# A change to a kernel

A Trainium2 kernel in Tile. Each change is traced through the code before it is run; then its result is given, and at the end why.

## The inputs

From the reference program:

~~~python
D_MODEL = 1024
BATCH = 1
SEQ = 256
DEPTH = 2
GRID_W = 64
CTX_LEN = 256
HEAD_DIM = 64
MIX_WIDTH = D_MODEL
A_HEADS = MIX_WIDTH // (2 * HEAD_DIM)
A_WIDTH = A_HEADS * HEAD_DIM
DECAY_LORA = 64
ICLR_LORA = 64
GATE_LORA = 128
B_HEADS = MIX_WIDTH // (2 * HEAD_DIM)
B_KV_HEADS = 2
WINDOW = 128
BLOCK = 128
C_HEADS = MIX_WIDTH // (2 * HEAD_DIM)
NA_KH = 8
NA_KW = 16
NA_QC = 16
NA_KC = 32
D_HEADS = MIX_WIDTH // (2 * HEAD_DIM)
D_KV_HEADS = 2
D_FF = 4 * D_MODEL
ROPE_BASE = 10000.0
NORM_EPS = 1e-6
GN_EPS = 64e-5
NEG_INF = -1e30
ATTN_SCALE = HEAD_DIM ** -0.5
N_EVEN = (DEPTH + 1) // 2
N_ODD = DEPTH // 2
A_IN = 3 * A_WIDTH + 2 * DECAY_LORA + 2 * ICLR_LORA + GATE_LORA
B_IN = (B_HEADS + 2 * B_KV_HEADS) * HEAD_DIM
C_IN = 3 * C_HEADS * HEAD_DIM
D_IN = (D_HEADS + 2 * D_KV_HEADS) * HEAD_DIM
EVEN_IN = A_IN + B_IN
ODD_IN = C_IN + D_IN
DEPTH_2 = 1
NSA_HEADS = 8
NSA_KV_GROUPS = 2
NSA_GROUP = NSA_HEADS // NSA_KV_GROUPS
NSA_HEAD_DIM = 64
ROPE_THETA = 500000.0
def setup_inputs(seed=0):
    out = dict(first_inputs(seed))
    for name, value in second_inputs(seed + 1).items():
        if name != "x":
            out[name + "_2"] = value
    return out
def setup_inputs(seed=0):
    import zlib
    import numpy as np
    out = dict(_drawn_inputs(seed))
    spreads = {}
    factors = {'a_w2': 8.0,
     'a_a0': 4.377,
     'a_gn_w': 3.195,
     'a_gn_b': 6.48,
     'b_sink': 8.0,
     'd_q_gain': 8.0,
     'd_k_gain': 8.0,
     'norm_mix_w_2': 4.207,
     'cmp_pe_k_2': 64.0,
     'cmp_pe_v_2': 64.0,
     'ret_gn_w_2': 8.0,
     'norm_ffn_w_2': 13.117,
     'ffn_conv_b_2': 26.881,
     'norm_final_w_2': 7.788,
     'c_rpb': 3.006}
    for name, (base, spread) in spreads.items():
        noise = np.random.default_rng([zlib.crc32(name.encode()), seed]).standard_normal(out[name].shape)
        drawn = base * np.exp(spread * noise) if base else spread * noise
        out[name] = jnp.asarray(drawn.astype(out[name].dtype))
    for name, factor in factors.items():
        out[name] = (out[name] * factor).astype(out[name].dtype)
    return out
~~~

## The kernel

This version passes the check below. Parts that the changes do not touch are left out, as marked.

~~~python
import math
from contextlib import ExitStack
import numpy as np
import concourse.bass as bass
import concourse.tile as tile
from concourse import mybir
from concourse._compat import with_exitstack
F32 = mybir.dt.float32
F32R = mybir.dt.float32r
AF = mybir.ActivationFunctionType
OP = mybir.AluOpType
AX = mybir.AxisListType
PSUM = bass.MemoryType.PSUM
NEG = -1e30
EPS = 1e-6
GN_EPS = 64e-5
CDEC = math.exp(-0.5)
def _const_tables():
# ... lines 19 to 49 left out
    on = (d < 16)[:, None]
# ... lines 51 to 76 left out
    ws = np.clip(qc - 8, 0, 48)
# ... lines 78 to 95 left out
_CGRP = {
    "c0": ["ident", "ones2", "hsel", "hsel2", "p_ax", "ax_cos", "ax_sin", "bandA", "bandB"],
    "c1": ["gm_f", "gm_b", "lv_f", "lv_b", "sc_f", "sc_b", "i64"],
# ... lines 99 to 101 left out
_COFF, _CSIZE = {}, {}
for _g, _names in _CGRP.items():
    _o = 0
    for _n in _names:
        _COFF[_n] = (_g, _o, _TAB[_n].shape[1])
        _o += _TAB[_n].shape[1]
    _CSIZE[_g] = _o
_PV = {}
_pvn = 0
for _n, _len in [
# ... lines 112 to 118 stand in the diff
    _PV[_n] = (_pvn, _len // 128)
    _pvn += _len // 128
_NPV = _pvn
@with_exitstack
def body(ctx: ExitStack, tc: tile.TileContext, A, out, dbg=None):
# ... lines 124 to 133 stand in the diff
        def take(name):
            b = banks[n[0] % len(banks)]
            n[0] += 1
            return psp.tile([128, 512], F32, name=name, tag=f"b{b}")
        return take
# ... lines 139 to 145 stand in the diff
    def load_const(g, pool):
        t_ = pool.tile([128, _CSIZE[g]], F32, name="cst_" + g)
        G.dma_start(t_, A["const_" + g])
# ... lines 149 to 158 stand in the diff
    neghalf = cp.tile([128, 16], F32, name="neghalf")
    G.memset(neghalf, -0.5)
    def rsqrt(x, scale, eps, n, name):
        r = sm.tile([128, n], F32, name=name, tag=f"rs{n}")
        G.tensor_scalar(r, x, scale, eps, op0=OP.mult, op1=OP.add)
# ... lines 164 to 172 stand in the diff
    def wchunk(W, r0, kt, c0, n):
        raw, _ = wraw(W, r0, kt, c0, n)
        hi = hl[0].tile([128, 1024], F32R, name="whi", tag="whi")
        lo = hl[0].tile([128, 1024], F32R, name="wlo", tag="wlo")
        tot = kt * n
        S.activation(hi[:, :tot], raw[:, :tot], AF.Copy)
        V.tensor_tensor(lo[:, :tot], raw[:, :tot], R(hi[:, :tot]), op=OP.subtract)
        r3 = lambda t_: t_[:, :tot].rearrange("p (k c) -> p k c", k=kt)
        return r3(hi), r3(lo)
    def wrows(W, r0, kt, c0, n=512):
        o = []
        for q in range(0, kt, 2):
            m = min(2, kt - q)
            h_, l_ = wchunk(W, r0 + q * 128, m, c0, n)
            o += [(h_[:, x, :], l_[:, x, :]) for x in range(m)]
        return o
    def mmW(p_, wh, wl, xh, xl, first, last):
        T.matmul(p_, wh, xh, start=first, stop=False)
        T.matmul(p_, wh, xl, start=False, stop=False)
        T.matmul(p_, wl, xh, start=False, stop=last)
    def mmX(p_, xh, xl, wh, wl, first, last):
# ... lines 194 to 200 stand in the diff
        while i < len(cols):
            take = [cols[i]]
            if i + 1 < len(cols) and cols[i + 1][0] == cols[i][0] + cols[i][1]:
                take.append(cols[i + 1])
            i += len(take)
# ... lines 206 to 212 stand in the diff
            for h in range(nh):
                a = lo_t + h * step
                for k0, (wh, wl) in chs:
                    o = 0
                    for (cc, w, tag), p_ in zip(take, pts):
                        for k in range(ks):
                            mmW(p_[:w, a - lo_t:a - lo_t + step], wh[:, k, o:o + w], wl[:, k, o:o + w],
                                xh[:, k0 + k, a:a + step], xl[:, k0 + k, a:a + step], k0 + k == 0, k0 + k == kt - 1)
                        o += w
            for (cc, w, tag), p_ in zip(take, pts):
                evac(tag, p_)
    def split(dst_h, dst_l, src):
        S.activation(dst_h, src, AF.Copy)
        V.tensor_tensor(dst_l, src, R(dst_h), op=OP.subtract)
    adaT = [cp.tile([128, 48, 2], F32, name=f"adaT{l}") for l in range(2)]
    sT = cp.tile([128, 8, 32], F32, name="sT")
    G.memset(sT, 0.0)
    for i, n in enumerate(("c", "c_ctx")):
        th = sm.tile([128, 8], F32, name="sth", tag="sth", bufs=1)
        S.activation(th, vec(n), AF.Tanh, scale=0.5)
# ... lines 233 to 242 stand in the diff
        r = sm.tile([128, 512], F32, name="adar", tag="junk4", bufs=1)
        S.activation(r, p_, AF.Copy)
        q_ = B_A("psA2")
        for b in range(4):
            T.transpose(q_[:, b * 128:(b + 1) * 128], r[:, b * 128:(b + 1) * 128], ident)
        a_ = sm.tile([128, 4, 2], F32, name="adas", tag="adas", bufs=2)
        V.tensor_reduce(a_, q_.rearrange("p (b g r) -> p b r g", b=4, g=4)[:, :, 0:2, :], axis=AX.X, op=OP.add)
        o, _w = _PV["b_ada"]
# ... lines 251 to 312 stand in the diff
        opened.append(cm)
        return cm, cm.__enter__()
    def cpool(*cms):
        for cm in cms:
            opened.remove(cm)
            cm.__exit__(None, None, None)
    def close_all():
# ... lines 320 to 349 stand in the diff
    lora = mix.tile([128, 3, 512], F32, name="lora")
    rkv = {}
    def pT_of(j):
        if j >= 12:
            return lora[:, j - 12, :]
        if j not in rkv:
            rkv[j] = mix.tile([128, 512], F32, name=f"rkv{j}", tag="rkv"[j // 4] + "T", bufs=4)
        return rkv[j]
    s3 = lambda ap: ap.rearrange("p (s t) -> p s t", s=2)
    def evac_a(j, p_):
        d_ = pT_of(j)
        S.activation(d_, p_, AF.Identity, scale=c0m[:, j:j + 1])
        V.scalar_tensor_tensor(s3(d_)[:, :, 1:256], s3(p_)[:, :, 0:255], vec("a_mu_prev", j, 1), s3(d_)[:, :, 1:256],
                               op0=OP.mult, op1=OP.add)
        V.scalar_tensor_tensor(s3(d_)[:, :, 0:255], s3(p_)[:, :, 1:256], vec("a_mu_next", j, 1), s3(d_)[:, :, 0:255],
                               op0=OP.mult, op1=OP.add)
        if j == 12:
            S.activation(d_, d_, AF.Tanh)
# ... lines 368 to 376 stand in the diff
        b_ = pool.tile([128, 256], F32, name="ropeb", tag="ropeb", bufs=2)
        V.tensor_tensor(b_, p_[:, :256], cst[sname], op=OP.mult)
        V.tensor_tensor(x, x, cst[cname], op=OP.mult)
        V.tensor_tensor(x, x, b_, op=OP.add)
    def v_rows(dst, src, n):
        p_ = B_P("psV")
        for i in range(n):
            T.transpose(p_[:, i * 128:(i + 1) * 128], src[:, i * 128:(i + 1) * 128], ident)
        S.activation(dst, p_[:, :n * 128].rearrange("p (i f) -> p i f", i=n), AF.Copy)
# ... lines 386 to 388 left out
    def evac_b(tag, p_):
        nm, t = tag
        if nm == "q":
            S.activation(qB[:, t, :], p_, AF.Copy, scale=0.125)
            rope_T(sm, qB[:, t, 256:512], "p_ax", "ax_cos", "ax_sin")
        elif nm == "k":
            S.activation(kB[:, 0, :], p_, AF.Copy)
            rope_T(sm, kB[:, 0, 256:512], "p_ax", "ax_cos", "ax_sin")
            swap_halves(kB[:, 1, :], kB[:, 0, :])
        else:
            v_ = sm.tile([128, 512], F32, name="vtmp", tag="junk4", bufs=1)
# ... lines 400 to 407 stand in the diff
        for pr in range(2):
            hs = heads[2 * pr:2 * pr + 2]
            pts, nm = [], sm.tile([128, 2], F32, name="nm", tag="nm")
            for x, hd in enumerate(hs):
                p_ = B_S("psS")
                pts.append(p_)
                for kap, o in kf(hd):
                    T.matmul(p_[:, o:o + kap.shape[-1]], qf(hd), kap, start=True, stop=flip is None)
                if flip is not None:
                    ap, o, n = flip(hd)
                    T.matmul(p_[:, o:o + n], cst["flip"], ap, start=False, stop=True)
                if bias is not None:
                    for ap, o, n in bias(hd):
# ... lines 421 to 428 left out
            for x, hd in enumerate(hs):
                sc = 1.0 if rq is None else rq(hs)[:, x:x + 1]
                S.activation(P[:, x, :], pts[x][:, :nk], AF.Exp, bias=nm[:, x:x + 1], scale=sc,
                             accum_out=sums[:, x:x + 1])
# ... lines 433 to 454 left out
        V.tensor_tensor(dst_l, ov, R(dst_h), op=OP.subtract)
    moB = [mob.tile([128, 4, 512], F32R, name=n) for n in ("moBh", "moBl")]
    nsink = cp.tile([128, 8], F32, name="nsink")
    G.dma_start(nsink, bass.AP(tensor=A["b_sink"].tensor, offset=A["b_sink"].offset, ap=[[0, 128], [1, 8]]))
    V.tensor_scalar(nsink, nsink, -1.0, None, op0=OP.mult)
    def b_attn():
        for seq in (0, 1):
            for i in range(2):
                for g in range(2):
                    tok = seq * 256 + i * 128
                    heads = [4 * g + x for x in range(4)]
                    qf = lambda hd: qB[64 * (hd % 2):64 * (hd % 2) + 64, hd // 2, tok:tok + 128]
                    def kf(hd):
                        t_ = kB[64 * (hd % 2):64 * (hd % 2) + 64, 0 if hd % 2 == g else 1, :]
                        return [(t_[:, 0:256], 0)] if seq == 0 else [(t_, 0)]
                    vf = lambda hd, j: vBn[:, j, g * 64:g * 64 + 64]
                    bias = None
                    if seq:
                        m_ = cst["bandA"] if i == 0 else cst["bandB"]
                        o = 256 + 128 if i == 0 else 256
                        bias = lambda hd: [(m_, o, 128)]
                    attn4(at, heads, qf, kf, vf, 512 if seq else 256,
                          moB[0][:, 2 * g:2 * g + 2, tok:tok + 128], moB[1][:, 2 * g:2 * g + 2, tok:tok + 128],
                          sink=lambda hs: nsink[:, hs[0]:hs[0] + 2], bias=bias)
# ... lines 479 to 490 stand in the diff
    hw0 = mix.tile([128, 8], F32, name="hw0")
    ha0 = mix.tile([128, 8], F32, name="ha0")
    hka = mix.tile([128, 4], F32, name="hka")
    hkb = mix.tile([128, 4], F32, name="hkb")
    V.tensor_scalar(hw0, vec("a_w0"), 0.5, None, op0=OP.mult)
    V.tensor_scalar(ha0, vec("a_a0"), 0.5, None, op0=OP.mult)
    V.tensor_scalar(hka, vec("a_k_a"), 0.5, None, op0=OP.mult)
# ... lines 498 to 500 left out
    def kappa(t):
        kk = kkt[t] = mix.tile([128, 512], F32, name=f"kk{t}", tag="kk", bufs=2)
        S.activation(kk, pT_of(4 + t), AF.Identity, scale=vec("a_k_k", t, 1))
        sq = rw.tile([128, 512], F32, name="sq", tag="sqk")
        V.tensor_tensor(sq, kk, kk, op=OP.mult)
# ... lines 506 to 512 left out
        p_ = B_PREP("psr")
# ... lines 514 to 517 left out
        p_ = B_PREP("psr")
        T.matmul(p_, cst["hsel2"][0:2, :], rnT, start=True, stop=True)
        V.tensor_tensor(kk, kk, p_, op=OP.mult)
# ... lines 521 to 524 left out
    for t_ in S0s:
# ... lines 526 to 530 left out
    for t_ in TPs + SPs:
# ... lines 532 to 536 left out
    def rwkv_par(n, t, d, s):
# ... lines 538 to 548 left out
        S.activation(sg, pw, AF.Tanh, scale=0.5, bias=hw0[:, col:col + 1])
        G.tensor_scalar(sg, sg, 1.0, 1.0, op0=OP.mult, op1=OP.add)
# ... lines 551 to 556 left out
        S.activation(E1, cs, AF.Exp, scale=-hc)
        lam = tl([128, 4], "lam", f"lam{y}")
        G.tensor_copy(lam, c4(E1)[:, :, 63 if d == 0 else 0])
        G.tensor_tensor(sg, cs, sg, op=OP.subtract)
        S.activation(sg, sg, AF.Exp, scale=-hc)
        S.activation(cs, cs, AF.Exp, scale=hc)
# ... lines 563 to 565 left out
        S.activation(ic, pa, AF.Tanh, scale=0.5, bias=ha0[:, col:col + 1])
# ... lines 567 to 574 left out
        G.tensor_scalar(b_, b_, 0.5, 0.0, op0=OP.mult, op1=OP.add)
# ... lines 576 to 604 left out
        p_ = pp("pbk")
# ... lines 606 to 612 left out
        p_ = pp("pkv")
# ... lines 614 to 637 left out
        G.tensor_tensor(f4(Sx), f4(GA), lvb(0), op=OP.mult)
# ... lines 639 to 675 left out
        a, s0 = (1, 0) if d == 0 else (0, 1)
# ... lines 677 to 680 left out
    def rwkv_rec(n, t, d, s, st):
# ... lines 682 to 684 left out
        order = [0, 1, 2, 3] if d == 0 else [3, 2, 1, 0]
# ... lines 686 to 703 left out
        for e in range(2):
            src = yp[0:64].rearrange("p (c e) h x -> p c e (h x)", e=2)[:, :, e, :]
            dst = yN[HF[e], 2 * s:2 * s + 2, :]
            if d == 0:
                S.activation(dst, src, AF.Copy)
            else:
                V.tensor_tensor(dst, dst, src, op=OP.add)
    def rwkv_out(t):
        y3 = yNt[t].rearrange("p i (h x) -> p (i h) x", h=2)
        yf = yNt[t].rearrange("p i x -> p (i x)")
        mu = sm.tile([128, 8], F32, name="mu", tag="mu")
        V.tensor_reduce(mu, y3, axis=AX.X, op=OP.add)
        V.tensor_scalar(mu, mu, 1.0 / 64, None, op0=OP.mult)
        V.tensor_tensor(y3, y3, mu[:, :, None].to_broadcast([128, 8, 64]), op=OP.subtract)
        sq = rw.tile([128, 512], F32, name="sqy", tag="sq")
        S.activation(sq, yf, AF.Square)
        va = sm.tile([128, 8], F32, name="va", tag="va")
# ... lines 721 to 733 stand in the diff
    moA = [mob.tile([128, 4, 512], F32R, name=n) for n in ("moAh", "moAl")]
    later = [(0, j) for j in range(4, 12)] + [(1, j) for j in range(12)]
    n = 0
    for t in range(4):
        if t == 0:
            kappa(0)
        for s in range(2):
            for d in range(2):
# ... lines 742 to 744 left out
                for a in later[len(later) * (n - 1) // 16:len(later) * n // 16]:
                    ada_chunk(*a)
# ... lines 747 to 751 left out
    cpool(cm_rw, cm_mix)
    if dbg == "mix0":
        for t in range(8):
            m_ = (moA if t < 4 else moB)[0]
            nc.sync.dma_start(out[0, 128 * (t % 2):128 * (t % 2) + 128, (t // 2) * 256:(t // 2) * 256 + 256],
                              R(m_[:, t % 4, 256:512]))
# ... lines 758 to 782 stand in the diff
        S.activation(hh, r_, AF.Square)
        G.tensor_tensor(r_, r_, r_, op=OP.mult)
        V.tensor_tensor(hl_, r_, R(hh), op=OP.subtract)
# ... lines 786 to 805 stand in the diff
        hl_ = ff.tile([128, 4, n], F32R, name="hlo", tag="hlo", bufs=2)
        gemm_T(A["w_ff1"][l], [(b * 512 + j * 128, 128, j) for j in range(4)], uh, ul,
               lambda j, p_: ff1_evac(ff, hh[:, j, :], hl_[:, j, :], p_[:, :n], n), halves=halves, toks=(0, n))
        return hh, hl_
    nxt = ff1_block(0, 0, 512, 2)
    for b in range(8):
# ... lines 812 to 814 left out
        ws = [wrows(A["w_ff2"][0], b * 512, 4, ch * 512) for ch in range(2)]
        for i in range(4):
            for ch in range(2):
                p_ = B_F2("pf2")
                for k in range(4):
                    mmX(p_, hh[:, k, i * 128:(i + 1) * 128], hlo[:, k, i * 128:(i + 1) * 128], *ws[ch][k], k == 0,
                        k == 3)
                a_ = acc[:, i, ch * 512:(ch + 1) * 512]
                if b == 0:
                    S.activation(a_, p_, AF.Copy)
                else:
# ... lines 826 to 836 stand in the diff
            nc.sync.dma_start(out[0, i * 128:(i + 1) * 128, :], h[2 + i])
        close_all()
        return
    cpool(cm_un)
    cm_mo, mop = opool("mo1", side="left")
    cm_mx, mx = opool("mx1", side="left")
    cm_at, at = opool("at1", side="right")
# ... lines 844 to 851 left out
    W_in = A["w_in_odd"][0]
    def rows_gemm(W, c0, n, tiles, evac):
        ws = wrows(W, 0, 8, c0, n)
# ... lines 855 to 859 left out
    gemm_T(W_in, [(512 + t * 128, 128, t) for t in range(4)], uh, ul, lambda t, p_: S.activation(kC[:, t, :], p_, AF.Copy),
           halves=2)
# ... lines 862 to 868 left out
    def c_attn(i, g):
# ... lines 870 to 877 left out
        half = lambda hd: slice(64 * (hd % 2), 64 * (hd % 2) + 64)
# ... lines 879 to 886 left out
    def evac_qd(t, p_):
# ... lines 888 to 890 left out
        s_ = B_P("pssq")
# ... lines 892 to 895 left out
    def evac_kvd(tag, p_):
# ... lines 897 to 904 left out
        s_ = B_P("pssk")
# ... lines 906 to 922 left out
    r_ = rsqrt(ssq.rearrange("p i x -> p (i x)"), 1.0, 64 * EPS, 16, "rq")
    V.tensor_copy(rqd.rearrange("p i x -> p (i x)"), r_)
    for i in range(2):
        for g in range(2):
            ts_ = slice(i * 128, (i + 1) * 128)
            half = lambda hd: slice(64 * (hd % 2), 64 * (hd % 2) + 64)
            attn4(at, [4 * g + x for x in range(4)], lambda hd: qD[half(hd), hd // 2, ts_],
                  lambda hd: [(kD[half(hd), 0 if hd % 2 == g else 1, :], 0)],
# ... lines 931 to 933 left out
    cpool(cm_at, cm_mx)
    cpool(cm_u)
    cm_u, up = opool("u2", side="right")
    cm_un, un = opool("un2", side="right")
# ... lines 938 to 951 stand in the diff
    nxt = ff1_block(1, 0, 256, 2)
    pacc = [[B_F4("pf4") for ch in range(2)] for i in range(2)]
    for b in range(8):
# ... lines 955 to 957 left out
        ws = [wrows(A["w_ff2"][1], b * 512, 4, ch * 512) for ch in range(2)]
        for i in range(2):
            for ch in range(2):
                for k in range(4):
                    mmX(pacc[i][ch], hh[:, k, tok(i)], hlo[:, k, tok(i)], *ws[ch][k], b == 0 and k == 0,
                        b == 7 and k == 3)
            if b == 7:
                post_norm_add(un, hx[i], pacc[i], grf, f"pf1{i}")
    cpool(cm_ff)
    if dbg == "x1":
        for i in range(2):
            nc.sync.dma_start(out[0, i * 128:(i + 1) * 128, :], hx[i])
# ... lines 970 to 977 stand in the diff
    oTh = ss_.tile([128, 4, 256], F32R, name="oTh")
    oTl = ss_.tile([128, 4, 256], F32R, name="oTl")
    cm_ns, ns = opool("ns", side="left")
    cm_at, at = opool("at2", side="right")
    W_in = A["w_in_2"][0]
# ... lines 983 to 987 left out
    G.memset(XC, 0.0)
# ... lines 989 to 1018 left out
        p_ = B_D("psg")
# ... lines 1020 to 1037 left out
    V.tensor_scalar(hq, hq, 0.044715, 1.0, op0=OP.mult, op1=OP.add)
    V.tensor_tensor(hq, hq, hx_, op=OP.mult)
    S.activation(hq, hq, AF.Tanh, scale=math.sqrt(2.0 / math.pi))
    V.scalar_tensor_tensor(hq, hq, 1.0, hx_, op0=OP.add, op1=OP.mult)
# ... lines 1042 to 1064 left out
    def n_attn(i):
# ... lines 1066 to 1075 left out
        V.tensor_reduce(mx_, Pc, axis=AX.X, op=OP.max)
# ... lines 1077 to 1079 left out
        V.tensor_reduce(su, Pc, axis=AX.X, op=OP.add)
# ... lines 1081 to 1088 left out
        for g in range(2):
            o_ = B_O("psO")
            for pr in range(2):
# ... lines 1092 to 1096 left out
                pts = []
                for x, hd in enumerate(hs):
# ... lines 1099 to 1103 left out
                    dg = pts[x][:, :, nk - 128:nk]
# ... lines 1105 to 1117 left out
                for x, hd in enumerate(hs):
                    tr = B_P("psP")
                    n_ = 0
# ... lines 1121 to 1126 left out
                    n_ = 0
                    for w in range(2):
                        for j in range(nt):
                            T.matmul(o_[64 * x:64 * x + 64, pr * 128:(pr + 1) * 128], vN[:, w, j, g * 64:g * 64 + 64],
                                     PT[:, n_ * 128:(n_ + 1) * 128], start=False, stop=w == 1 and j == nt - 1,
                                     skip_group_check=True)
# ... lines 1133 to 1142 left out
    V.tensor_scalar(hg, vec("ret_gn_w_2"), 0.5, None, op0=OP.mult)
# ... lines 1144 to 1148 left out
    for ch in range(2):
# ... lines 1150 to 1175 left out
    for hd in range(4):
        q_, k_ = qk[:, 0, hd, :], qk[:, 1, hd, :]
        PT = r2.tile([128, 2, 256], F32, name="PTr", tag="PTr", bufs=2)
        p_ = B_S("psSr")
# ... lines 1180 to 1184 left out
        p_ = B_P("pso")
# ... lines 1186 to 1192 left out
        V.tensor_reduce(mv, p3, axis=AX.X, op=OP.add)
        V.tensor_scalar(mv, mv, 1.0 / 256, None, op0=OP.mult)
        va = sm.tile([128, 2], F32, name="var", tag="nm")
        for i in range(2):
            o = oN[i][:, hd * 256:(hd + 1) * 256]
            V.tensor_scalar(o, p3[:, i, :], mv[:, i:i + 1], None, op0=OP.subtract)
            junk = sm.tile([128, 1024], mybir.dt.bfloat16, name="junk", tag="junk4", bufs=1)
# ... lines 1200 to 1204 left out
        p_ = B_S("psT")
        for e in range(2):
            for i in range(2):
                T.transpose(p_[:, e * 256 + i * 128:e * 256 + i * 128 + 128],
                            oN[i][:, hd * 256 + e * 128:hd * 256 + e * 128 + 128], ident)
        o_ = r2.tile([128, 512], F32, name="orr", tag="orr", bufs=2)
        V.tensor_tensor(o_, p_, sgr[:, 2 * hd:2 * hd + 2, :].rearrange("p a t -> p (a t)"), op=OP.mult)
        split(orh[:, 2 * hd:2 * hd + 2, :].rearrange("p a t -> p (a t)"),
              orl[:, 2 * hd:2 * hd + 2, :].rearrange("p a t -> p (a t)"), o_)
# ... lines 1214 to 1216 left out
    def evac_yb(j, p_):
        t_ = r2.tile([128, 256], F32, name="yb", tag="yb", bufs=2)
        V.tensor_tensor(t_, p_[:, :256], gm[:, j, :], op=OP.mult)
        V.tensor_tensor(t_, t_, accv(j), op=OP.add)
        split(mgh[:, j, :], mgl[:, j, :], t_)
    gemm_T(A["w_ret_branch_2"][0], [(j * 128, 128, j) for j in range(8)], orh, orl, evac_yb, toks=(0, 256))
    cpool(cm_r2, cm_u)
# ... lines 1224 to 1239 stand in the diff
        w_ = lambda j: vec("ffn_conv_w_2", j * 44 + c, 1)
        S.activation(dst, p_, AF.Identity, scale=w_(2), bias=vec("ffn_conv_b_2", c, 1))
        V.scalar_tensor_tensor(dst[:, 1:], p_[:, 0:255], w_(1), dst[:, 1:], op0=OP.mult, op1=OP.add)
        V.scalar_tensor_tensor(dst[:, 2:], p_[:, 0:254], w_(0), dst[:, 2:], op0=OP.mult, op1=OP.add)
    def up_pair(j0, hh, hlo, o):
        wg, wv = [[wchunk(W_up, k0 * 128, 4, c, 256) for k0 in (0, 4)] for c in (j0 * 128, 2816 + j0 * 128)]
        for j in range(2):
            p_ = B_D("psU")
            for q, w in enumerate((wg, wv)):
                for k in range(8):
                    wh, wl = w[k // 4]
                    mmW(p_[:, q * 256:(q + 1) * 256], wh[:, k % 4, j * 128:(j + 1) * 128],
                        wl[:, k % 4, j * 128:(j + 1) * 128], uh[:, k, :], ul[:, k, :], k == 0, k == 7)
# ... lines 1253 to 1268 left out
    for b in range(6):
# ... lines 1270 to 1273 left out
        ws = [wrows(W_dn, b * 512, nk, ch * 512) for ch in range(2)]
        for i in range(2):
            for ch in range(2):
                for k in range(nk):
                    mmX(pacc[i][ch], hh[:, k, tok(i)], hlo[:, k, tok(i)], *ws[ch][k], b == 0 and k == 0,
                        b == 5 and k == nk - 1)
    for i in range(2):
# ... lines 1281 to 1294 stand in the diff
        np.concatenate([np.asarray(inputs[n]).reshape(-1, 128).T if n not in ("d_q_gain", "d_k_gain")
                        else np.concatenate([np.asarray(inputs[n])] * 2, 1).reshape(-1, 128).T
                        for n in _PV], axis=1))
# ... lines 1298 to 1300 left out
def kernel(**inputs):
# ... lines 1302 to 1305 left out
    aps = {n: nc.dram_tensor(f"in_{n}_dram", a.shape, mybir.dt.from_np(a.dtype), kind="ExternalInput").ap()
# ... lines 1307 to 1312 left out
~~~

## The check

Each version is built for the chip and then run in the instruction-level simulator with its race detector on. The run must end, and the outputs must be finite and agree with the reference within bounds. A version can fail by a data race, a semaphore race, a deadlock, NaN or inf, wrong values, a read of memory that it has not written, or a refusal by the build. The simulator fills memory that was never written with NaN and refuses most reads of bytes that still belong to an earlier tile. Tile gives a tile its slot at its first write; tiles of one tag take their slots in the order in which the code first writes them, while other ready work may be reordered; a deadlock over slots is found when the kernel is built.

## Change 1, to the kernel above

~~~diff
--- before.py
+++ after.py
@@ -112,7 +112,7 @@
     ("b_ada", 2 * 6144), ("g_pre_mix", 2048), ("g_post_mix", 2048), ("g_pre_ff", 2048), ("g_post_ff", 2048),
     ("a_mu_prev", 1920), ("a_mu_next", 1920), ("a_w0", 1024), ("a_a0", 1024), ("a_k_k", 512), ("a_k_a", 512),
     ("a_r_k", 512), ("a_gn_w", 512), ("a_gn_b", 512), ("d_q_gain", 128), ("d_k_gain", 128),
-    ("norm_mix_w_2", 1024), ("norm_ffn_w_2", 1024), ("ret_gn_w_2", 1024),
+    ("ret_gn_w_2", 1024),
     ("ffn_conv_w_2", 3 * 5632), ("ffn_conv_b_2", 5632), ("c", 1024), ("c_ctx", 1024),
     ("cmp_pe_k_2", 2048), ("cmp_pe_v_2", 2048),
 ]:
@@ -124,10 +124,8 @@
     nc = tc.nc
     V, S, G, T = nc.vector, nc.scalar, nc.gpsimd, nc.tensor
     R = lambda ap: ap.bitcast(F32)
-    RAW = 3
     cp = ctx.enter_context(tc.tile_pool(name="cp", bufs=1))
     sm = ctx.enter_context(tc.tile_pool(name="sm", bufs=4))
-    rawp = ctx.enter_context(tc.tile_pool(name="rawp", bufs=RAW))
     psp = ctx.enter_context(tc.tile_pool(name="psp", bufs=1, space=PSUM))
     def ring(*banks):
         n = [0]
@@ -139,7 +137,8 @@
     B_D = ring(0, 1)
     B_S, B_P, B_O = ring(2, 3, 4), ring(5, 6), ring(7)
     B_N, B_A = ring(6, 7), ring(7)
-    B_O0, B_O1 = ring(0, 1, 2, 3), ring(4, 5)
+    B_O0, B_O1 = ring(0, 1, 2, 4), ring(5, 3)
+    B_6, B_H = ring(0, 1, 2, 3, 4, 5), ring(0, 1, 2, 3)
     B_F2, B_F4 = ring(2, 3, 4, 5), ring(2, 3, 4, 5)
     B_PREP, B_INV, B_REC = ring(0, 1, 2), (ring(3), ring(4), ring(5)), ring(6)
     cst = {}
@@ -149,10 +148,10 @@
         for n in _CGRP[g]:
             _, o, w = _COFF[n]
             cst[n] = t_[:, o:o + w]
+    pv = cp.tile([128, _NPV], F32, name="pv")
+    G.dma_start(pv, A["pvec"])
     load_const("c0", cp)
     ident = cst["ident"]
-    pv = cp.tile([128, _NPV], F32, name="pv")
-    G.dma_start(pv, A["pvec"])
     def vec(n, i=0, k=None):
         o, w = _PV[n]
         return pv[:, o + i:o + (w if k is None else i + k)]
@@ -164,9 +163,9 @@
         y = sm.tile([128, n], F32, name=name + "y", tag=f"rsy{n}")
         G.tensor_tensor(y, r, neghalf[:, :n], op=OP.pow)
         return y
-    hl = [None]
+    hl = [None, 3]
     def wraw(W, r0, kt, c0, n, name="raw"):
-        t_ = rawp.tile([128, 1024], F32, name=name, tag="raw")
+        t_ = hl[0].tile([128, 1024], F32, name=name, tag="raw", bufs=hl[1])
         v_ = t_[:, :kt * n].rearrange("p (k c) -> p k c", k=kt)
         nc.sync.dma_start(v_, W[r0:r0 + kt * 128, c0:c0 + n].rearrange("(k p) c -> p k c", p=128))
         return t_, v_
@@ -194,7 +193,7 @@
         T.matmul(p_, xh, wh, start=first, stop=False)
         T.matmul(p_, xh, wl, start=False, stop=False)
         T.matmul(p_, xl, wh, start=False, stop=last)
-    def gemm_T(W, cols, xh, xl, evac, halves=0, toks=(0, 512), kt=8, bank=None):
+    def gemm_T(W, cols, xh, xl, evac, halves=0, toks=(0, 512), kt=8):
         lo_t, hi_t = toks
         i = 0
         grp = 0
@@ -206,7 +205,7 @@
             n = sum(c[1] for c in take)
             ks = kt if kt * n <= 1024 else kt // 2
             chs = [(k0, wchunk(W, k0 * 128, ks, take[0][0], n)) for k0 in range(0, kt, ks)]
-            pts = [(bank or B_D)("psT") for _ in take]
+            pts = [(B_H if grp < halves else B_D)("psT") for _ in take]
             nh = 2 if grp < halves else 1
             grp += 1
             step = (hi_t - lo_t) // nh
@@ -233,10 +232,15 @@
         t2 = sm.tile([128, 8], F32, name="sth2", tag="sth2", bufs=1)
         V.scalar_tensor_tensor(t2, th, 1.0, vec(n), op0=OP.add, op1=OP.mult)
         V.tensor_scalar(sT[:, :, i], t2, 0.5, None, op0=OP.mult)
-    def ada_chunk(l, j):
+    def ada_chunk(l, j, pool=None):
         p_ = B_A("psA")
         for q in range(4):
-            _, w = wraw(A["w_ada"][l], q * 256, 2, j * 512, 512, name="wada")
+            if pool is None:
+                _, w = wraw(A["w_ada"][l], q * 256, 2, j * 512, 512, name="wada")
+            else:
+                w = pool.tile([128, 1024], F32, name="wada", tag="wada", bufs=4).rearrange("p (k c) -> p k c", k=2)
+                nc.sync.dma_start(w, A["w_ada"][l][q * 256:q * 256 + 256, j * 512:j * 512 + 512]
+                            .rearrange("(k p) c -> p k c", p=128))
             for k in range(2):
                 g = (2 * q + k) % 4
                 T.matmul(p_[32 * g:32 * g + 32, :], sT[:, 2 * q + k, :], w[:, k, :], start=q < 2, stop=q >= 2)
@@ -251,62 +255,78 @@
         o += l * 48 + j * 4
         V.tensor_tensor(adaT[l][:, 4 * j:4 * j + 4, :], a_, pv[:, o:o + 4][:, :, None].to_broadcast([128, 4, 2]),
                         op=OP.add)
-    def gain_vec(gname, l, part, who, name):
-        t_ = cp.tile([128, 8], F32, name=name)
-        V.scalar_tensor_tensor(t_, adaT[l][:, 8 * part:8 * part + 8, who], 1.0, vec(gname, 8 * l, 8), op0=OP.add,
-                               op1=OP.mult)
+    def gain_vec(gname, l, part, who, name, o=0, n=8):
+        t_ = cp.tile([128, n], F32, name=name)
+        V.scalar_tensor_tensor(t_, adaT[l][:, 8 * part + o:8 * part + o + n, who], 1.0, vec(gname, 8 * l + o, n),
+                               op0=OP.add, op1=OP.mult)
         return t_
-    def shift_vec(l, part, who):
-        return adaT[l][:, 8 * part:8 * part + 8, who]
-    def bcast_rows(pool, tvec, name, tag):
+    def bcast_rows(pool, tvec, name, tag, scale=1.0):
         o = pool.tile([128, 1024], F32, name=name, tag=tag)
         for h in range(2):
             p_ = B_N("psB")
             for j in range(4):
                 T.transpose(p_[:, j * 128:(j + 1) * 128], tvec[:, 4 * h + j:4 * h + j + 1].to_broadcast([128, 128]),
                             ident)
-            S.activation(o[:, h * 512:(h + 1) * 512], p_, AF.Copy)
+            S.activation(o[:, h * 512:(h + 1) * 512], p_, AF.Copy, scale=scale)
         return o
-    def gate_rows(pool, l, part, gname, who, name, tag="grow"):
+    def gain_rows(pool, gname, l, part, who, name, tag):
+        t_ = sm.tile([128, 8], F32, name="gt_" + name, tag="gt", bufs=2)
+        V.scalar_tensor_tensor(t_, adaT[l][:, 8 * part:8 * part + 8, who], 1.0, vec(gname, 8 * l, 8), op0=OP.add,
+                               op1=OP.mult)
+        return bcast_rows(pool, t_, "gr_" + name, tag)
+    def gate_rows(pool, l, part, gname, who, name, tag):
         t_ = sm.tile([128, 8], F32, name="gt_" + name, tag="gt", bufs=2)
         V.tensor_tensor(t_, adaT[l][:, 8 * part:8 * part + 8, who], vec(gname, 8 * l, 8), op=OP.mult)
-        return bcast_rows(pool, t_, "gr_" + name, tag)
-    def rstd_of(pieces, width, name):
+        return bcast_rows(pool, t_, "gr_" + name, tag, 32.0)
+    def shift_rows(l, part, who, name):
+        t_ = sm.tile([128, 8], F32, name="st_" + name, tag="gt", bufs=2)
+        V.tensor_copy(t_, adaT[l][:, 8 * part:8 * part + 8, who])
+        p_ = B_N("psSh")
+        T.transpose(p_[0:8, 0:128], t_, ident)
+        o = sm.tile([8, 128], F32, name="s8_" + name, tag=f"s8{who}", bufs=1)
+        V.tensor_copy(o, p_[0:8, 0:128])
+        return o
+    def rstd_of(pieces, name):
         ss = sm.tile([128, 2], F32, name="ss" + name, tag="ss")
         for i, ap in enumerate(pieces):
             junk = sm.tile([128, 1024], mybir.dt.bfloat16, name="junk", tag="junk4", bufs=1)
-            S.activation(junk[:, :ap.shape[-1]], ap, AF.Square, accum_out=ss[:, i:i + 1])
-        if len(pieces) == 2:
-            s1 = sm.tile([128, 1], F32, name="s1" + name, tag="s1")
-            G.tensor_tensor(s1, ss[:, 0:1], ss[:, 1:2], op=OP.add)
-        else:
-            s1 = ss[:, 0:1]
-        return rsqrt(s1, 1.0 / width, EPS, 1, "r" + name)
-    def norm_T(pool, h, gs, sh, uh, ul, name):
-        r = rstd_of([h], 1024, name)
-        xn = pool.tile([128, 1024], F32, name="xn" + name, tag="xn")
-        V.tensor_scalar(xn, h, r, None, op0=OP.mult)
-        u = pool.tile([128, 8, 128], F32, name="u" + name, tag="u")
+            S.activation(junk[:, :512], ap, AF.Square, accum_out=ss[:, i:i + 1])
+        q = sm.tile([128, 1], F32, name="q" + name, tag="rs1")
+        G.tensor_scalar(q, ss[:, 0:1], ss[:, 1:2], 1024 * EPS, op0=OP.add, op1=OP.add)
+        r = sm.tile([128, 1], F32, name="r" + name, tag="rsy1")
+        G.tensor_tensor(r, q, neghalf[:, :1], op=OP.pow)
+        return r
+    HS = (slice(0, 512), slice(512, 1024))
+    def diag_of(r, name):
+        d = sm.tile([128, 128], F32, name="dg" + name, tag="dg", bufs=2)
+        V.tensor_scalar(d, ident, r, 32.0, op0=OP.mult, op1=OP.mult)
+        return d
+    def norm_T(pool, h, grow, s8, uh, ul, name):
+        r = rstd_of([h[:, x] for x in HS], name)
+        gx = pool.tile([128, 1024], F32, name="gx" + name, tag="gx")
+        for x in HS:
+            V.tensor_tensor(gx[:, x], h[:, x], grow[:, x], op=OP.mult)
+        d = diag_of(r, name)
         for half in range(2):
             p_ = B_N("psN")
+            if s8 is not None:
+                for j in range(4):
+                    f = 4 * half + j
+                    T.matmul(p_[:, j * 128:(j + 1) * 128], s8, ident[0:8, f:f + 1].to_broadcast([8, 128]),
+                             start=j == 0, stop=False, skip_group_check=True)
             for j in range(4):
                 f = 4 * half + j
-                T.transpose(p_[:, j * 128:(j + 1) * 128], xn[:, f * 128:(f + 1) * 128], ident)
-            for j in range(4):
-                f = 4 * half + j
-                if sh is None:
-                    V.tensor_scalar(u[:, f, :], p_[:, j * 128:(j + 1) * 128], gs[:, f:f + 1], None, op0=OP.mult)
-                else:
-                    V.tensor_scalar(u[:, f, :], p_[:, j * 128:(j + 1) * 128], gs[:, f:f + 1], sh[:, f:f + 1],
-                                    op0=OP.mult, op1=OP.add)
-        split(uh, ul, u)
+                T.matmul(p_[:, j * 128:(j + 1) * 128], gx[:, f * 128:(f + 1) * 128], d, start=s8 is None, stop=True,
+                         skip_group_check=True)
+            fs = slice(4 * half, 4 * half + 4)
+            split(uh[:, fs, :], ul[:, fs, :], p_.rearrange("p (f t) -> p f t", f=4))
     def post_norm_add(pool, h, o_parts, grow, name):
-        r = rstd_of(o_parts, 1024, name)
+        r = rstd_of(o_parts, name)
         t_ = pool.tile([128, 1024], F32, name="pn" + name, tag="xn")
-        for i, ap in enumerate(o_parts):
-            s_ = slice(i * 512, (i + 1) * 512)
-            V.scalar_tensor_tensor(t_[:, s_], ap, r, grow[:, s_], op0=OP.mult, op1=OP.mult)
-            V.tensor_tensor(h[:, s_], h[:, s_], t_[:, s_], op=OP.add)
+        for x, ap in zip(HS, o_parts):
+            V.tensor_tensor(t_[:, x], ap, grow[:, x], op=OP.mult)
+        for x in HS:
+            V.scalar_tensor_tensor(h[:, x], t_[:, x], r, h[:, x], op0=OP.mult, op1=OP.add)
     opened = []
     def opool(name, bufs=1, side=None):
         cm = tc.tile_pool(name=name, bufs=bufs, side=side)
@@ -320,30 +340,48 @@
         cpool(*opened[::-1])
     LAT, CTX = 0, 1
     cm_mob, mob = opool("mob", side="left")
+    cm_hl, hl[0] = opool("hl0", bufs=2, side="left")
+    hl[1] = 3
     cm_mix, mix = opool("mixB", side="left")
     cm_u, up = opool("u0", bufs=1, side="left")
-    cm_hl, hl[0] = opool("hl0", bufs=2, side="right")
     cm_un, un = opool("un0", bufs=2, side="right")
     def hsrc(i):
         src = A["ctx"] if i < 2 else A["x"]
         return src[0, (i % 2) * 128:(i % 2) * 128 + 128, :]
-    h0 = []
+    tok = lambda i: slice(i * 128, (i + 1) * 128)
+    xT = un.tile([128, 8, 512], F32, name="xT", tag="xT", bufs=1)
     for i in range(4):
-        t_ = un.tile([128, 1024], F32, name=f"hin{i}", tag="hin")
-        nc.sync.dma_start(t_, hsrc(i))
-        h0.append(t_)
-    for j in range(4):
-        ada_chunk(0, j)
+        h_ = un.tile([128, 1024], F32, name=f"hin{i}", tag="hin", bufs=3)
+        nc.sync.dma_start(h_, hsrc(i))
+        d = diag_of(rstd_of([h_[:, x] for x in HS], f"a{i}"), f"a{i}")
+        for half in range(2):
+            p_ = B_6("psN")
+            for j in range(4):
+                f = 4 * half + j
+                T.matmul(p_[:, j * 128:(j + 1) * 128], h_[:, f * 128:(f + 1) * 128], d, start=True, stop=True)
+            o_ = xT[:, 4 * half:4 * half + 4, tok(i)]
+            pv_ = p_.rearrange("p (f t) -> p f t", f=4)
+            if half:
+                V.tensor_copy(o_, pv_)
+            else:
+                S.activation(o_, pv_, AF.Copy)
     uh = up.tile([128, 8, 512], F32R, name="uh", tag="uh")
     ul = up.tile([128, 8, 512], F32R, name="ul", tag="ul")
-    gs = {w: gain_vec("g_pre_mix", 0, 1, w, f"gs0{w}") for w in (LAT, CTX)}
-    for i in range(4):
-        w = CTX if i < 2 else LAT
-        norm_T(un, h0[i], gs[w], shift_vec(0, 0, w), uh[:, :, i * 128:(i + 1) * 128], ul[:, :, i * 128:(i + 1) * 128],
-               f"a{i}")
-    cpool(cm_un)
-    cm_attB, attB = opool("attB", side="left")
-    cm_at, at = opool("at0", side="right")
+    def modulated(kh):
+        gs = {w: gain_vec("g_pre_mix", 0, 1, w, f"gs0{w}{kh}", 4 * kh, 4) for w in (LAT, CTX)}
+        for j in range(4):
+            f = 4 * kh + j
+            u_ = un.tile([128, 512], F32, name="u_", tag="u_")
+            for w in (CTX, LAT):
+                c_ = slice(256 * (1 - w), 256 * (1 - w) + 256)
+                if (j + w) % 2:
+                    S.activation(u_[:, c_], xT[:, f, c_], AF.Identity, scale=gs[w][:, j:j + 1],
+                                 bias=adaT[0][:, f, w:w + 1])
+                else:
+                    V.tensor_scalar(u_[:, c_], xT[:, f, c_], gs[w][:, j:j + 1], adaT[0][:, f, w:w + 1], op0=OP.mult,
+                                    op1=OP.add)
+            S.activation(uh[:, f, :], u_, AF.Copy)
+            (G if j == 1 else V).tensor_tensor(ul[:, f, :], u_, R(uh[:, f, :]), op=OP.subtract)
     c0m = cp.tile([128, 15], F32, name="c0m")
     V.tensor_tensor(c0m, vec("a_mu_prev"), vec("a_mu_next"), op=OP.add)
     V.tensor_scalar(c0m, c0m, -1.0, 1.0, op0=OP.mult, op1=OP.add)
@@ -368,9 +406,6 @@
         if j == 14:
             S.activation(d_, d_, AF.Tanh, scale=0.5)
             V.tensor_scalar(d_, d_, 0.5, 0.5, op0=OP.mult, op1=OP.add)
-    qB = attB.tile([128, 4, 512], F32, name="qB")
-    kB = attB.tile([128, 2, 512], F32, name="kB")
-    vBn = attB.tile([128, 4, 128], F32, name="vBn")
     def rope_T(pool, x, pname, cname, sname):
         p_ = B_P("psR")
         T.matmul(p_[:, :256], cst[pname], x, start=True, stop=True)
@@ -400,8 +435,33 @@
             S.activation(v_, p_, AF.Copy)
             v_rows(vBn, v_, 4)
     W_in = A["w_in_even"][0]
-    gemm_T(W_in, [(1920 + t * 128, 128, ("q", t)) for t in range(4)] + [(2432, 128, ("k", 0)), (2560, 128, ("v", 0))],
-           uh, ul, evac_b, halves=1)
+    pts = {}
+    groups = ((2432, (("k", 0), ("v", 0))), (1920, (("q", 0), ("q", 1))), (2176, (("q", 2), ("q", 3))))
+    ada_chunk(0, 0, un)
+    ada_chunk(0, 2, un)
+    for kh in range(2):
+        modulated(kh)
+        ws = [wchunk(W_in, kh * 512, 4, c0, 256) for c0, _ in groups[:2]]
+        if kh == 0:
+            ada_chunk(0, 1, un)
+            ada_chunk(0, 3, un)
+        for pr, (c0, tags) in enumerate(groups):
+            wh, wl = ws[pr] if pr < 2 else wchunk(W_in, kh * 512, 4, c0, 256)
+            for x in range(2):
+                if kh == 0:
+                    pts[pr, x] = B_6("psT")
+                for k in range(4):
+                    mmW(pts[pr, x], wh[:, k, x * 128:(x + 1) * 128], wl[:, k, x * 128:(x + 1) * 128],
+                        uh[:, 4 * kh + k, :], ul[:, 4 * kh + k, :], kh + k == 0, kh == 1 and k == 3)
+    cpool(cm_un)
+    cm_attB, attB = opool("attB", side="left")
+    cm_at, at = opool("at0", side="right")
+    qB = attB.tile([128, 4, 512], F32, name="qB")
+    kB = attB.tile([128, 2, 512], F32, name="kB")
+    vBn = attB.tile([128, 4, 128], F32, name="vBn")
+    for pr in range(3):
+        for x in range(2):
+            evac_b(groups[pr][1][x], pts[pr, x])
     def attn4(pool, heads, qf, kf, vf, nk, dst_h, dst_l, sink=None, bias=None, rq=None, flip=None):
         nt = nk // 128
         o_ = B_O("psO")
@@ -479,12 +539,12 @@
     b_attn()
     proj_a = lambda js: gemm_T(W_in, [(j * 128, 128, j) for j in js], uh, ul, evac_a)
     proj_a((12, 13, 14) + tuple(x * 4 + t for t in range(4) for x in range(3)))
-    cpool(cm_at, cm_attB, cm_u, cm_hl)
+    cpool(cm_at, cm_attB, cm_u)
     cm_rw, rw = opool("rw", side="right")
-    load_const("c1", mix)
-    W2 = mix.tile([128, 512], F32, name="W2")
-    A2 = mix.tile([128, 512], F32, name="A2")
-    G2 = mix.tile([128, 512], F32, name="G2")
+    load_const("c1", rw)
+    W2 = rw.tile([128, 512], F32, name="W2")
+    A2 = rw.tile([128, 512], F32, name="A2")
+    G2 = rw.tile([128, 512], F32, name="G2")
     G.dma_start(W2, A["a_w2"][0].rearrange("d l c -> (d l) c"))
     G.dma_start(A2, A["a_a2"][0].rearrange("d l c -> (d l) c"))
     G.dma_start(G2, A["a_g2"][0])
@@ -721,13 +781,13 @@
         V.tensor_reduce(va, sq.rearrange("p (h x) -> p h x", h=8), axis=AX.X, op=OP.add)
         rs = rsqrt(va, 1.0 / 64, GN_EPS, 8, "gn")
         V.tensor_tensor(y3, y3, rs[:, :, None].to_broadcast([128, 8, 64]), op=OP.mult)
-        p_ = B_PREP("pyt")
+        p_ = B_A("pyt")
         for i in range(4):
             T.transpose(p_[:, i * 128:(i + 1) * 128], yNt[t][:, i, :], ident)
         o_ = rw.tile([128, 512], F32, name="ya", tag="sq")
         S.activation(o_, p_, AF.Identity, scale=vec("a_gn_w", t, 1), bias=vec("a_gn_b", t, 1))
         V.tensor_tensor(o_, o_, bvt[t], op=OP.add)
-        g_ = B_PREP("pg")
+        g_ = B_A("pg")
         T.matmul(g_, G2[:, t * 128:(t + 1) * 128], sgl, start=True, stop=True)
         V.tensor_tensor(o_, o_, g_, op=OP.mult)
         split(moA[0][:, t, :], moA[1][:, t, :], o_)
@@ -758,25 +818,27 @@
         close_all()
         return
     cm_res, res = opool("res", side="right")
-    cm_hl, hl[0] = opool("hl1", bufs=6, side="right")
+    cm_res, res = opool("res", side="right")
     cm_u, up = opool("u1", side="right")
     cm_un, un = opool("un1", side="right")
     h = [res.tile([128, 1024], F32, name=f"h{i}", tag=f"h{i}") for i in range(4)]
     for i in range(4):
         G.dma_start(h[i], hsrc(i))
-    def proj_rows(W, x_of, tiles, done):
-        first = {}
-        for ch in range(2):
-            ws = wrows(W, 0, 8, ch * 512)
+    def proj_rows(W, x_of, tiles, done, order=(0, 1, 2, 3), between=None):
+        ps = {i: B_O0("pso") for i in tiles}
+        for n_, q in enumerate(order):
+            wh, wl = wchunk(W, q * 256, 2, 0, 512)
             for i in tiles:
-                p_ = (B_O0 if ch == 0 else B_O1)("pso")
-                for k in range(8):
-                    xh_, xl_ = x_of(k, i)
-                    mmX(p_, xh_, xl_, ws[k][0], ws[k][1], k == 0, k == 7)
-                if ch == 0:
-                    first[i] = p_
-                else:
-                    done(i, [first[i], p_])
+                for k in range(2):
+                    mmX(ps[i], *x_of(2 * q + k, i), wh[:, k, :], wl[:, k, :], n_ + k == 0, n_ == 3 and k == 1)
+        if between is not None:
+            between()
+        ws = wrows(W, 0, 8, 512)
+        for i in tiles:
+            p_ = B_O1("pso")
+            for k in range(8):
+                mmX(p_, *x_of(k, i), *ws[k], k == 0, k == 7)
+            done(i, [ps[i], p_])
     def ff1_evac(pool, hh, hl_, p_, n):
         r_ = pool.tile([128, n], F32, name="ffr", tag="ffr", bufs=2)
         S.activation(r_, p_, AF.Relu)
@@ -786,20 +848,25 @@
     def new_u():
         return (up.tile([128, 8, 512], F32R, name="uh", tag="uh"), up.tile([128, 8, 512], F32R, name="ul", tag="ul"))
     who = lambda i: CTX if i < 2 else LAT
-    gr = {w: gate_rows(un, 0, 2, "g_post_mix", w, f"m0{w}", tag=f"grow{w}") for w in (CTX, LAT)}
-    gs = {w: gain_vec("g_pre_ff", 0, 4, w, f"gs1{w}") for w in (LAT, CTX)}
+    gr = {w: gate_rows(un, 0, 2, "g_post_mix", w, f"m0{w}", f"grow{w}") for w in (CTX, LAT)}
+    gn = {w: gain_rows(un, "g_pre_ff", 0, 4, w, f"n0{w}", f"gain{w}") for w in (CTX, LAT)}
+    s8 = {w: shift_rows(0, 3, w, f"n0{w}") for w in (CTX, LAT)}
     uh, ul = new_u()
     def after_mix0(i, parts):
         post_norm_add(un, h[i], parts, gr[who(i)], f"pm0{i}")
-        norm_T(un, h[i], gs[who(i)], shift_vec(0, 3, who(i)), uh[:, :, i * 128:(i + 1) * 128],
-               ul[:, :, i * 128:(i + 1) * 128], f"f0{i}")
+        norm_T(un, h[i], gn[who(i)], s8[who(i)], uh[:, :, tok(i)], ul[:, :, tok(i)], f"f0{i}")
     def x_mix0(k, i):
         m_ = moA if k < 4 else moB
         return [m_[q][:, k % 4, i * 128:(i + 1) * 128] for q in range(2)]
-    proj_rows(A["w_out"][0], x_mix0, range(4), after_mix0)
-    cpool(cm_mob)
+    def more_weights():
+        cm_hx[0], hl[0] = opool("hlx", bufs=4, side="left")
+    cm_hx = [None]
+    proj_rows(A["w_out"][0], x_mix0, range(4), after_mix0, (2, 3, 0, 1), more_weights)
+    cpool(cm_hx[0], cm_hl, cm_mob)
+    cm_hl, hl[0] = opool("hl1", bufs=5, side="left")
+    hl[1] = 4
     cm_ff, ff = opool("ff0", side="left")
-    gr = {w: gate_rows(un, 0, 5, "g_post_ff", w, f"f0{w}", tag=f"grow{w}") for w in (CTX, LAT)}
+    gr = {w: gate_rows(un, 0, 5, "g_post_ff", w, f"f0{w}", f"grow{w}") for w in (CTX, LAT)}
     acc = ff.tile([128, 4, 1024], F32, name="acc")
     def ff1_block(l, b, n, halves):
         hh = ff.tile([128, 4, n], F32R, name="hh", tag="hh", bufs=2)
@@ -826,11 +893,11 @@
                     V.tensor_tensor(a_, a_, p_, op=OP.add)
             if b == 7:
                 post_norm_add(un, h[i], [acc[:, i, 0:512], acc[:, i, 512:1024]], gr[who(i)], f"pf0{i}")
-    gs = {w: gain_vec("g_pre_mix", 1, 1, w, f"gs2{w}") for w in (LAT, CTX)}
+    gn = {w: gain_rows(un, "g_pre_mix", 1, 1, w, f"n1{w}", f"gain{w}") for w in (CTX, LAT)}
+    s8 = {w: shift_rows(1, 0, w, f"n1{w}") for w in (CTX, LAT)}
     uh, ul = new_u()
     for i in range(4):
-        norm_T(un, h[i], gs[who(i)], shift_vec(1, 0, who(i)), uh[:, :, i * 128:(i + 1) * 128],
-               ul[:, :, i * 128:(i + 1) * 128], f"m1{i}")
+        norm_T(un, h[i], gn[who(i)], s8[who(i)], uh[:, :, tok(i)], ul[:, :, tok(i)], f"m1{i}")
     cpool(cm_ff)
     if dbg == "u1_lat":
         for i in range(2):
@@ -938,14 +1005,15 @@
     def new_u2():
         return (up.tile([128, 8, 256], F32R, name="uh", tag="uh"), up.tile([128, 8, 256], F32R, name="ul", tag="ul"))
     hx = h[2:4]
-    grm = gate_rows(un, 1, 2, "g_post_mix", LAT, "m1", tag="grow0")
-    grf = gate_rows(un, 1, 5, "g_post_ff", LAT, "f1", tag="grow1")
-    gsf = gain_vec("g_pre_ff", 1, 4, LAT, "gsf1")
+    grm = gate_rows(un, 1, 2, "g_post_mix", LAT, "m1", "grow0")
+    grf = gate_rows(un, 1, 5, "g_post_ff", LAT, "f1", "grow1")
+    gnf = gain_rows(un, "g_pre_ff", 1, 4, LAT, "n1f", "gain0")
+    s8f = shift_rows(1, 3, LAT, "n1f")
     uh, ul = new_u2()
     tok = lambda i: slice(i * 128, (i + 1) * 128)
     def after_mix1(i, parts):
         post_norm_add(un, hx[i], parts, grm, f"pm1{i}")
-        norm_T(un, hx[i], gsf, shift_vec(1, 3, LAT), uh[:, :, tok(i)], ul[:, :, tok(i)], f"f1{i}")
+        norm_T(un, hx[i], gnf, s8f, uh[:, :, tok(i)], ul[:, :, tok(i)], f"f1{i}")
     proj_rows(A["w_out"][1], lambda k, i: (moh[:, k, tok(i)], mol[:, k, tok(i)]), range(2), after_mix1)
     cpool(cm_mo)
     cm_ff, ff = opool("ff1", side="left")
@@ -970,8 +1038,13 @@
         close_all()
         return
     uh, ul = new_u2()
+    def drow(pool, n, name, tag):
+        t_ = pool.tile([128, 1024], F32, name=name, tag=tag)
+        G.dma_start(t_, bass.AP(tensor=A[n].tensor, offset=A[n].offset, ap=[[0, 128], [1, 1024]]))
+        return t_
+    gns = drow(res, "norm_mix_w_2", "gns", "h0")
     for i in range(2):
-        norm_T(un, hx[i], vec("norm_mix_w_2"), None, uh[:, :, tok(i)], ul[:, :, tok(i)], f"s0{i}")
+        norm_T(un, hx[i], gns, None, uh[:, :, tok(i)], ul[:, :, tok(i)], f"s0{i}")
     cpool(cm_un)
     cm_ss, ss_ = opool("ss", side="left")
     load_const("c3", ss_)
@@ -1224,16 +1297,15 @@
     cm_u, up = opool("u3", side="right")
     cm_un, un = opool("un3", side="right")
     uh, ul = new_u2()
+    gnf2 = drow(un, "norm_ffn_w_2", "gnf2", "gain0")
     def after_mix2(i, parts):
         for q in range(2):
             V.tensor_tensor(hx[i][:, q * 512:(q + 1) * 512], hx[i][:, q * 512:(q + 1) * 512], parts[q], op=OP.add)
-        norm_T(un, hx[i], vec("norm_ffn_w_2"), None, uh[:, :, tok(i)], ul[:, :, tok(i)], f"s1{i}")
+        norm_T(un, hx[i], gnf2, None, uh[:, :, tok(i)], ul[:, :, tok(i)], f"s1{i}")
     proj_rows(A["w_mix_out_2"][0], lambda k, i: (mgh[:, k, tok(i)], mgl[:, k, tok(i)]), range(2), after_mix2)
     cpool(cm_rt, cm_ss)
     cm_ff, ff = opool("ff2", side="left")
-    grow = res.tile([128, 1024], F32, name="growf", tag="h0")
-    nf = A["norm_final_w_2"]
-    G.dma_start(grow, bass.AP(tensor=nf.tensor, offset=nf.offset, ap=[[0, 128], [1, 1024]]))
+    grow = drow(res, "norm_final_w_2", "growf", "h0")
     pacc = [[B_F4("pf5") for ch in range(2)] for i in range(2)]
     W_up, W_dn = A["w_ffn_up_2"][0], A["w_ffn_down_2"][0]
     def conv(dst, p_, c):
@@ -1281,14 +1353,15 @@
         for ch in range(2):
             s_ = slice(ch * 512, (ch + 1) * 512)
             V.tensor_tensor(hx[i][:, s_], hx[i][:, s_], pacc[i][ch], op=OP.add)
-        r = rstd_of([hx[i]], 1024, f"fin{i}")
-        o_ = un.tile([128, 1024], F32, name=f"o{i}", tag="xn")
-        V.scalar_tensor_tensor(o_, hx[i], r, grow, op0=OP.mult, op1=OP.mult)
-        nc.sync.dma_start(out[0, tok(i), :], o_)
+        V.tensor_tensor(grow_ := un.tile([128, 1024], F32, name=f"o{i}", tag="gx"), hx[i], grow, op=OP.mult)
+        r = rstd_of([hx[i][:, x] for x in HS], f"fin{i}")
+        V.tensor_scalar(grow_, grow_, r, 32.0, op0=OP.mult, op1=OP.mult)
+        nc.sync.dma_start(out[0, tok(i), :], grow_)
     close_all()
 _INS = ["x", "ctx", "w_ada", "w_in_even", "w_in_odd", "w_out", "w_ff1", "w_ff2", "a_w2", "a_a2", "a_g2", "b_sink",
         "c_rpb", "w_in_2", "cmp_w1_k_2", "cmp_w2_k_2", "cmp_w1_v_2", "cmp_w2_v_2", "w_nsa_branch_2",
-        "w_ret_branch_2", "w_mix_out_2", "w_ffn_up_2", "w_ffn_down_2", "norm_final_w_2"]
+        "w_ret_branch_2", "w_mix_out_2", "w_ffn_up_2", "w_ffn_down_2", "norm_final_w_2",
+        "norm_mix_w_2", "norm_ffn_w_2"]
 def _arrays(inputs):
     a = {n: np.ascontiguousarray(inputs[n]) for n in _INS}
     a["pvec"] = np.ascontiguousarray(
~~~

### Trace

**Step 1, the hunks in order.**
- `_PV` loses `norm_mix_w_2` and `norm_ffn_w_2`; `_INS` gains both at the end.
- `rawp` goes. `raw` tiles now come from `hl[0]` with `bufs=hl[1]`.
- Rings: `B_O0` is (0,1,2,4), `B_O1` is (5,3), `B_6` and `B_H` are new. `pv` is loaded earlier.
- `gemm_T` drops `bank` and uses `B_H` for halved groups.
- `ada_chunk` may take its weights from a pool given to it.
- `gain_vec`, `bcast_rows`, `gain_rows`, `gate_rows`, `shift_rows`, `rstd_of`, `diag_of`, `norm_T` and `post_norm_add` are new or rewritten.
- Layer 0 front: `xT`, `modulated`, six PSUM tiles held over two K halves, and `attB` opened later.
- `c1`, `W2`, `A2`, `G2` move to `rw`; `rwkv_out` uses `B_A`.
- `opool("res")` stands twice. `proj_rows` is reordered, with pool `hlx`; `hl1` goes to the left side.
- Callers take row gains and `s8`; `drow` loads gain rows; the final norm is rewritten.

**Step 2, normalisation algebra.** `q = ss0 + ss1 + 1024*EPS` and `r = q^-0.5`, so 32r = 1/sqrt(mean + EPS). `diag_of` multiplies by `r, 32.0`. `gate_rows` passes scale 32.0, and `post_norm_add` multiplies by plain `r`. The final norm multiplies by `r, 32.0`. `gain_rows` keeps scale 1.0, and its user `norm_T` has the 32 in `d`. Each path holds exactly one factor 32. Both squared pieces are 512 wide, which fits `junk[:, :512]`, for `acc` halves and PSUM parts alike.

**Step 3, `norm_T` in PSUM.** `s8` is [8,128], made by transposing [128,8] into `p_[0:8, 0:128]`; row f holds features f*128 to f*128+127. With rhs `ident[0:8, f:f+1]` broadcast, out[m,n] = s8[f,m], the shift. Do the flags keep it? j=0 has start=True and clears the bank's bits. j=1..3 have start=False on clear bits in disjoint columns, so they overwrite and set. The four `gx` matmuls follow with start=False and add. This is the first idiom of the Trainium skill's PSUM page. With `s8 is None` each matmul starts and finishes its own columns, and later clears touch bits only. The operand is `gx`.T @ diag, K = tokens, giving the transposed scaled rows. `split` reads PSUM once per instruction, so the one-PSUM-input rule is kept.

**Step 4, layer 0 modulation.** `modulated(0)` reads `adaT[0]` columns 0..3 (chunk 0) and 8..11 (chunk 2); both are traced before it. `modulated(1)` reads 4..7 and 12..15, chunks 1 and 3, traced in the kh=0 trip. Columns: w=CTX=1 gives 0:256, w=0 gives 256:512, which matches `hsrc`, where tiles 0 and 1 are ctx. The GpSimd subtraction at j==1 has only SBUF operands, so the ban on PSUM there is not touched. `u_` has two slots from `bufs=2`, and every use ends within its j.

**Step 5, the six held tiles.** The `psN` tiles take B_6 eight times, so `pts` start at 8 mod 6 = 2: (k)2, (v)3, (q0)4, (q1)5, (q2)0, (q3)1. `ada_chunk` uses bank 7 only. Start is true at kh+k==0 and stop at kh=1, k=3, so each bank has one group. The weight chunks: two slots each of `whi` and `wlo`; the third chunk waits on pr 0's matmuls, which need only `ws[0]` and u. No circle there.

**Step 6, evacuation against `B_P`.** `evac_b(("k",0))` calls `rope_T`, whose `psR` takes `B_P` = bank 5 first, while q1 still sits in bank 5. Can this lock? The `psR` matmul waits for q1's only reader, `S.activation(qB[:, t, :], p_, ...)` at t=1. That activation needs q1's matmuls and the `qB` slot, and neither needs `psR`. Its later rope works on `qB`, not on `p_`. Ready work may be reordered past the stalled matmul, so q1 is evacuated and the slot is freed. It costs time; there is no cycle. The next takes alternate between 6 and 5 behind already evacuated tiles.

**Step 7, `proj_rows`.** Four `ps` in banks 0,1,2,4; `B_O1` in 5,3; `B_N` in 6,7: disjoint. Order (2,3,0,1): first trip q=2 gives k 4,5 with start at n_+k==0; last trip q=1 gives k 2,3 with stop at n_==3, k==1. Rows q*256 match k = 2q, 2q+1. `wrows(W,0,8,512)` makes four chunks and holds all of them; `hlx` has 4 slots and `hl1` 5. The two-slot `hl0` serves only the streamed half in layer 0, one chunk at a time. `done` takes [ps, p_] in column order.

**Step 8, pool stacks.** Left: mob, hl0, mixB, u0, attB. `cpool(cm_at, cm_attB, cm_u)` and `cpool(cm_rw, cm_mix)` pop from the top. Then hlx is on mob, hl0, and `cpool(cm_hx[0], cm_hl, cm_mob)` pops in order; hl1 then lies at the bottom. The `later` ada chunks find `hl0` still open. The doubled `res` leaves one empty pool under the used one; both are in `opened` and `close_all` exits them in reverse. It holds no tile, so no bytes are taken.

**Step 9, `gemm_T` halves and `B_H`.** `ff1_block(0,0,512,2)` makes two groups over banks 0 to 3, evacuated at once. `ff1_block(1,0,256,2)` stands before `pacc` takes 2..5. The in-loop calls are left out; a nonzero halves there would meet held banks, and that cannot be seen. Hidden uses of `bank=` are also not visible.

**Step 10, tag reuse.** `gns` takes `res` tag `h0`; layer 1 uses `h[2:4]`, so h[0] has had its last use. `growf` comes later on the same tag, after `norm_T` has read `gns`. `gain0` in un3 is a fresh pool. `s80` is rewritten only after the former readers in code. `G2` and `c1` in `rw` are read before `cpool(cm_rw, ...)`. In `rwkv_out`, `pyt` is read into `o_` before `pg` takes bank 7.

**Step 11, space.** At `proj_rows` of layer 0: mob 32, hl0 28, hlx 44, res 16, u1 32, un1 24 = 176 KiB, plus `cp` and `sm`, roughly 20 KiB by the visible tiles, against about 208. At ff0: hl1 56, ff about 52, right side 72 = 180. In the rwkv phase `hl0` stays open, 16 KiB more for `whi` and `wlo` than before; the sizes of `rw` and `mix` are left out, so that total cannot be formed.

**Step 12, weighing.** No printed line leads to a fault. The riskiest access is `psR` on the bank still held by q1, closed by q1's independent `S.activation` into `qB`. What remains is the space total in the rwkv phase and the unseen loop calls. The forecast is that the version passes, with a build refusal over space as the main alternative.

Verdict before the run: it passes the check (chance of passing: 80 in 100).

### Result

The version passed the check.

## Why change 1 passed

A near version deadlocked:

~~~text
DeadlockException: Deadlock detected!
Tile gt_n11_9160 (needed by I-9161, InstTensorScalarPtr from kernel.py::274) is waiting for a slot of tag 'gt' of pool 'sm' (bufs=2); all of that tag's slots are held by gt_f00_6736, gt_f01_6721.
Tile whi_6403 (needed by I-6405, InstActivation from kernel.py::177) is waiting for a slot of tag 'whi' (without tag= or offset=, a tile's tag is its name) of pool 'hl0' (bufs=2); all of that tag's slots are held by whi_6391, whi_6397.
Tile gns_12987 (needed by I-12988, InstDMACopy from kernel.py::1038) is waiting for a slot of tag 'h0' of pool 'res' (bufs=1); all of that tag's slots are held by h0_6183.
[cut]
~~~

From that version to this one:

~~~diff
--- before.py
+++ after.py
@@ -825,5 +825,5 @@
     for i in range(4):
         G.dma_start(h[i], hsrc(i))
-    def proj_rows(W, x_of, tiles, done, order=(0, 1, 2, 3)):
+    def proj_rows(W, x_of, tiles, done, order=(0, 1, 2, 3), between=None):
         ps = {i: B_O0("pso") for i in tiles}
         for n_, q in enumerate(order):
@@ -832,4 +832,6 @@
                 for k in range(2):
                     mmX(ps[i], *x_of(2 * q + k, i), wh[:, k, :], wl[:, k, :], n_ + k == 0, n_ == 3 and k == 1)
+        if between is not None:
+            between()
         ws = wrows(W, 0, 8, 512)
         for i in tiles:
@@ -857,6 +859,9 @@
         m_ = moA if k < 4 else moB
         return [m_[q][:, k % 4, i * 128:(i + 1) * 128] for q in range(2)]
-    proj_rows(A["w_out"][0], x_mix0, range(4), after_mix0, (2, 3, 0, 1))
-    cpool(cm_hl, cm_mob)
+    def more_weights():
+        cm_hx[0], hl[0] = opool("hlx", bufs=4, side="left")
+    cm_hx = [None]
+    proj_rows(A["w_out"][0], x_mix0, range(4), after_mix0, (2, 3, 0, 1), more_weights)
+    cpool(cm_hx[0], cm_hl, cm_mob)
     cm_hl, hl[0] = opool("hl1", bufs=5, side="left")
     hl[1] = 4
~~~

The easiest place to break was the second half of `proj_rows` in layer 0. `ws = wrows(W, 0, 8, 512)` makes four chunks, and every tile reads all four. The pool `hl0` has two `whi` slots.

In the near version `hl[0]` was still `hl0` there. The third chunk waits for a slot of the first. That slot is freed only after tiles 2 and 3 have read it. `B_O1` has two banks, so tile 2's `p_` waits until tile 0's is finished, and tile 0 needs the third chunk for k 4 and 5. Reordering cannot break this circle. The message fits: `whi_6403` waits on pool `hl0` (bufs=2), held by `whi_6391` and `whi_6397`. The waits on `gt` and `h0` are likely downstream.

In the passing version, `between()` runs before `wrows`. `more_weights` sets `hl[0]` to `hlx` with `bufs=4`, so all four chunks have slots. The streamed first half uses each chunk for all tiles before the next, so two slots are enough. Later `proj_rows` calls have `hl1` with 5.

The deciding rule, slots held until the last reader, comes from the code and the message. The near version gave no program, so nothing reaches a chip.

The trace in hindsight. Step 7 decided it: `wrows` "makes four chunks and holds all of them; `hlx` has 4 slots and `hl1` 5". It did not work out the circle through the two banks of `B_O1`, and step 12 ranked `psR` on bank 5 as the riskiest access instead. The recounts hold: 8 mod 6 = 2, 176 KiB at `proj_rows`, 180 KiB at ff0, 16 KiB growth in the rwkv phase. The figure "roughly 20 KiB" for `cp` and `sm` in step 11 is a guess, and steps 9 and 10 touch left-out lines. The pass settles the doubts on rwkv space, on the hidden `ff1_block` calls and on any hidden `bank=` use, as far as build and simulator go.

To carry over. When a projection keeps all its weight chunks for several row tiles, count the chunks against the slots of the pool current at that call, and check whether the accumulator banks force one tile to finish before later tiles can release the first chunk.
